# A change to a kernel

A Trainium2 kernel in raw Bass. Each change is traced through the code before it is run; then its result is given, and at the end why.

## The inputs

From the reference program:

~~~python
D_MODEL = 2048
BATCH = 1
SEQ = 256
DEPTH = 1
DEC_BATCH = 8
DEC_SEQ = 4
PAST_LEN = 1024
PAGE_SIZE = 128
A_HEADS = 8
A_DQK = 128
A_DV = 256
A_QK_W = A_HEADS * A_DQK
A_V_W = A_HEADS * A_DV
A_CHUNK = 64
GATE_CAP = 15.0
B_HEADS = 16
B_Q_LORA = 512
B_KV_LORA = 512
B_NOPE = 128
B_ROPE = 64
B_QK = B_NOPE + B_ROPE
B_V = 128
ROPE_THETA = 10000.0
Q_BLOCK = 128
ATTN_SCALE = B_QK ** -0.5
D_FF = 5632
CONV_W = 3
EPS = 1e-6
IN_SPLITS = (A_QK_W, A_QK_W, A_V_W, A_V_W, A_HEADS, A_HEADS, B_Q_LORA, B_KV_LORA, B_ROPE, D_MODEL, D_MODEL)
D_IN = sum(IN_SPLITS)
kernel_name = 'hybrid_mlstm_mla_convffn_step'
~~~

The reference program's inputs, by name, type and shape:

~~~text
x_prompt: float32 [1, 256, 2048]
x_sample: float32 [8, 4, 2048]
cache_kv_latent: float32 [1, 80, 128, 512]
cache_k_rope: float32 [1, 80, 128, 64]
state_mlstm_C: float32 [1, 8, 8, 128, 256]
state_mlstm_n: float32 [1, 8, 8, 128]
state_mlstm_m: float32 [1, 8, 8]
state_conv: float32 [1, 8, 2, 11264]
page_table: int32 [8, 8]
g_attn_norm: float32 [1, 2048]
w_in: float32 [1, 2048, 11344]
b_gates: float32 [1, 16]
g_q_a: float32 [1, 512]
w_uq: float32 [1, 512, 16, 192]
g_qk_nope_q: float32 [1, 128]
g_qk_rope_q: float32 [1, 32]
g_kv_a: float32 [1, 512]
w_uk: float32 [1, 512, 16, 128]
w_uv: float32 [1, 512, 16, 128]
g_qk_nope_k: float32 [1, 128]
g_qk_rope_k: float32 [1, 32]
g_mlstm_out: float32 [1, 2048]
w_branch_a: float32 [1, 2048, 2048]
w_branch_b: float32 [1, 2048, 2048]
w_out: float32 [1, 2048, 2048]
g_ffn_norm: float32 [1, 2048]
w_up: float32 [1, 2048, 11264]
w_conv: float32 [1, 3, 11264]
b_conv: float32 [1, 11264]
w_down: float32 [1, 5632, 2048]
~~~

## The kernel

This version passes the check below. Parts that the changes do not touch are left out, as marked.

~~~python
from contextlib import ExitStack
import math
import numpy as np
import concourse.bass as bass
from concourse import mybir
F32 = mybir.dt.float32
F32R = mybir.dt.float32r
I32 = mybir.dt.int32
ALU = mybir.AluOpType
ACT = mybir.ActivationFunctionType
AX = mybir.AxisListType
P = 128
D = 2048
KC = D // P
S_P, NB, S_S = 256, 8, 4
N_S = NB * S_S
T = S_P + N_S
# ... lines 18 to 21 left out
AH, DQK, DV = 8, 128, 256
BH, QL, KVL, NOPE, ROPE, BV = 16, 512, 512, 128, 64, 128
# ... lines 24 to 33 left out
O_I, O_CQ, O_CKV, O_KR, O_GA, O_GB = 6144, 6160, 6672, 7184, 7248, 9296
GRP = FC // 2
KD = GRP // 2
class At:
    def __init__(self, c, step=0, i=None):
        self.c, self.step, self.i = c, step, i
    def __add__(self, k):
        return At(self.c + k, self.step, self.i)
    def __sub__(self, k):
        return self + (-k)
    def of(self, mul=1, add=0):
        if self.i is None:
            return self.c * mul + add
        return self.i * (self.step * mul) + (self.c * mul + add)
    def div(self, n, add=0, mul=1):
        if self.i is None:
            return (self.c // n + add) * mul
        return self.i * (self.step // n * mul) + (self.c // n + add) * mul
    def mod(self, n):
        return self.c % n
def need(eng, sem, value):
    if isinstance(value, int) and value < 1:
        return
    eng.wait_ge(sem, value)
class Own:
    def __init__(self, sem):
        self.sem, self.count = sem, At(0)
    def step(self, eng, ins):
# ... lines 62 to 70 left out
def constants():
    parts, at, n = [], {}, 0
# ... lines 73 to 78 left out
        at[name] = (n, a.shape[0], a.shape[1])
# ... lines 80 to 115 left out
    first = (at, parts)
    parts, at, n = [], {}, 0
# ... lines 118 to 120 left out
    frm, to = row[:, None], row[None, :]
# ... lines 122 to 124 left out
def build(nc, A, O):
    ctx = ExitStack()
    def sb(stack, name, shape, dt=F32):
        return stack.enter_context(nc.sbuf_tensor(name, shape, dt))
    def lasting(name):
        return ctx.enter_context(nc.semaphore(name))
    phase_sems = []
    def sem(name):
        phase_sems.append(nc.alloc_semaphore(name=name))
        return phase_sems[-1]
# ... lines 135 to 146 left out
    with ctx:
        bank = [ctx.enter_context(nc.psum_tensor(f"bank{i}", [P, 512], F32)) for i in range(8)]
# ... lines 149 to 153 left out
        xnH = sb(ctx, "xnH", [P, KC, T], F32R)
        xnL = sb(ctx, "xnL", [P, KC, T], F32R)
# ... lines 156 to 158 left out
        def arena(name, shape, at, dt=F32):
# ... lines 160 to 180 left out
        def store(eng, dst, src, add=1):
# ... lines 182 to 186 left out
        w_in_v = A["w_in"][0].rearrange("(k p) n -> p k n", p=P)
        wa_v = A["w_branch_a"][0].rearrange("(k p) n -> p k n", p=P)
        wb_v = A["w_branch_b"][0].rearrange("(k p) n -> p k n", p=P)
# ... lines 190 to 195 left out
        w_done = lasting("w_done")
        z_free = [lasting(f"z_free{s}") for s in range(4)]
        def w_load(sp, n, view, col, width=P, k0=0, kc=KC):
            need(sp, w_lo, n.of(1, -3))
            slot = stage[:, n.mod(4), :].rearrange("p (k m) -> p k m", m=P)
            src = view[:, k0:k0 + kc, bass.ds(col, width)]
            sp.dma_start(slot[:, 0:kc, 0:width], src).then_inc(w_landed[n.mod(4)], 16)
        def split_hi(act, n, width=P, kc=KC):
            need(act, w_landed[n.mod(4)], n.div(4, 1, 16))
            need(act, w_done, n.of(1, -1))
            a = stage[:, n.mod(4), :].rearrange("p (k m) -> p k m", m=P)[:, 0:kc, 0:width]
            h = ws["hi"][:, n.mod(2), :].rearrange("p (k m) -> p k m", m=P)[:, 0:kc, 0:width]
            act.activation(h, a, ACT.Copy).then_inc(w_hi, 1)
        def split_lo(dve, n, width=P, kc=KC):
            need(dve, w_hi, n.of(1, 1))
            a = stage[:, n.mod(4), :].rearrange("p (k m) -> p k m", m=P)[:, 0:kc, 0:width]
            h = ws["hi"][:, n.mod(2), :].rearrange("p (k m) -> p k m", m=P)[:, 0:kc, 0:width]
            lo = ws["lo"][:, n.mod(2), :].rearrange("p (k m) -> p k m", m=P)[:, 0:kc, 0:width]
            dve.tensor_tensor(lo, a, h.bitcast(F32), ALU.subtract).then_inc(w_lo, 1)
        def block(pe, n, z, xH, xL, width=P, kc=KC, first=True, last=True, ready=None):
            need(pe, w_hi, n.of(1, 1))
            if first:
                need(pe, z_free[z.mod(4)], z.div(4))
            out = bank[z.mod(4)][0:width, 0:T]
            for k in range(kc):
                if ready is not None:
                    ready(k)
                hi = ws["hi"][:, n.mod(2), k * P:k * P + width]
                pe.matmul(out, hi, xH(k), start=first and k == 0, stop=False)
                pe.matmul(out, hi, xL(k), start=False, stop=False)
            need(pe, w_lo, n.of(1, 1))
            for k in range(kc):
                lo = ws["lo"][:, n.mod(2), k * P:k * P + width]
                mm = pe.matmul(out, lo, xH(k), start=False, stop=last and k == kc - 1)
            mm.then_inc(w_done, 1)
        ws = {"hi": w_hi_t, "lo": w_lo_t}
        N0 = 9
# ... lines 233 to 254 left out
        class Norm:
# ... lines 256 to 261 left out
            def add(self, pe, c):
# ... lines 263 to 281 left out
            def vector(self, dve):
# ... lines 283 to 285 left out
                for c in range(self.n):
                    if self.H is not None:
                        if c >= 2:
                            dve.wait_ge(nm["lo"], self.lo0() + c - 1)
                        dst = self.buf["y"][:, c % 2, :]
                    else:
                        dst = self.src[:, c, :]
# ... lines 293 to 300 left out
            def low(self, dve, c):
                dve.wait_ge(nm["hi"], self.h0 + c + 1)
                dve.tensor_tensor(self.L[:, c, :], self.buf["y"][:, c % 2, :], self.H[:, c, :].bitcast(F32), ALU.subtract).then_inc(nm["lo"], 1)
# ... lines 304 to 311 left out
        GW = 2 * BQK
        QCH, KCH, VCH = 0, BH // 2, BH // 2 + 4
# ... lines 314 to 316 left out
        with ExitStack() as heads:
# ... lines 318 to 397 left out
            with nc.Block() as blk:
                @blk.sync
                def _(sp):
# ... lines 401 to 435 left out
                    def chunk(i):
                        if i < 4:
                            sp.wait_ge(w_lo, N0 + i - 3)
                        else:
                            read(i - 4)
                        view, c0, width = ((uq_v, i * GW, GW) if i < KCH else (uk_v, (i - KCH) * 512, 512) if i < VCH else
                                           (uv_v, (i - VCH) * 512, 512))
                        sp.dma_start(chunk_of(i, width), view[:, :, c0:c0 + width]).then_inc(c_land[slot_of(i)], 16)
# ... lines 444 to 477 left out
                def _(pe):
# ... lines 479 to 550 left out
                    def squares(p):
# ... lines 552 to 557 left out
                        for a in range(2):
                            h = 2 * p + a
                            g, j = h % 4, h // 4
                            at = slice(a * ROPE, (a + 1) * ROPE)
# ... lines 562 to 625 left out
                    for h in range(BH + 3):
# ... lines 627 to 631 left out
                        if h == 1:
# ... lines 633 to 639 left out
                            for a in range(2):
                                at = slice(a * ROPE, (a + 1) * ROPE)
# ... lines 642 to 692 left out
                    def scores(p):
# ... lines 694 to 702 left out
                        for t, (c0, c1) in enumerate(((0, P), (P, 3 * P))):
# ... lines 704 to 706 left out
                            for a in range(2):
                                h = 2 * p + a
                                at = slice(a * ROPE, (a + 1) * ROPE)
# ... lines 710 to 729 left out
                    def step(p):
# ... lines 731 to 751 left out
                def _(act):
# ... lines 753 to 765 left out
                    def high(c):
                        act.wait_ge(x_y, c + 1)
                        act.activation(xnH[:, c, :], y[:, c % 2, :], ACT.Copy).then_inc(x_H, 1)
# ... lines 769 to 783 left out
                    def small(m):
# ... lines 785 to 789 left out
                        dst = cqT if m < 4 else ckvT
# ... lines 791 to 927 left out
                def _(pool):
                    for p in range(PAIRS):
                        for a in range(2):
                            h = 2 * p + a
                            pool.wait_ge(q_sq, h + 1)
                            pool.tensor_copy(smp[:, h, :], sqq[:, h % 4, S_P:]).then_inc(q_smp, 1)
                        pool.wait_ge(q_rsq, p + 1)
                        pool.tensor_copy(sqrS[:, p, :], sqr[:, p % 2, S_P:]).then_inc(q_smp, 1)
                    pool.wait_ge(c_done, PAIRS)
                    for h in range(BH):
                        pool.wait_ge(k_sq, h + 1)
                        pool.tensor_copy(sqkS[:, h, :], sqk[:, h % 4, S_P:]).then_inc(k_smp, 1)
                @blk.vector
                def _(dve):
# ... lines 942 to 956 left out
                    def low(c):
                        dve.wait_ge(x_H, c + 1)
                        dve.tensor_tensor(xnL[:, c, :], y[:, c % 2, :], xnH[:, c, :].bitcast(F32), ALU.subtract).then_inc(x_L, 1)
# ... lines 960 to 1103 left out
        with ExitStack() as ph:
# ... lines 1105 to 1172 left out
            with nc.Block() as blk:
                @blk.sync
                def _(sp):
                    def load(b, j):
                        v = sp.value_load(page[0:1, bass.ds(b.of(NPG, j), 1)], min_val=0, max_val=NPOOL - 1)
                        dst = latf[:, b.mod(2), j]
                        need(sp, f_o, b.of(NJ, j + 1 - 2 * NJ))
                        sp.dma_start(dst[:, 0:KVL], lat_v[bass.ds(v, 1)].rearrange("o p c -> (o p) c")).then_inc(f_in[b.mod(2)][j // HALF], 16)
                        sp.dma_start(dst[:, KVL:], kr_v[bass.ds(v, 1)].rearrange("o p c -> (o p) c")).then_inc(f_in[b.mod(2)][j // HALF], 16)
# ... lines 1182 to 1218 left out
                def _(pe):
# ... lines 1220 to 1227 left out
                    def keys(b, j):
                        a = j % 2
                        pe.wait_ge(f_lo, b.of(NPG, j + 1))
                        for g in range(4):
# ... lines 1232 to 1235 left out
                            for k in range(LC):
                                h, lo = latH[:, a, k * P:(k + 1) * P], latL[:, a, k * P:(k + 1) * P]
# ... lines 1238 to 1241 left out
                    def scores(b, j):
# ... lines 1243 to 1249 left out
                        for k in range(LC):
                            h, lo = latH[:, a, k * P:(k + 1) * P], latL[:, a, k * P:(k + 1) * P]
# ... lines 1252 to 1374 left out
                def _(act):
                    def hi(b, j):
                        act.wait_ge(f_t, b.of(NPG, j + 1))
                        need(act, f_s, b.of(NPG, j - 1))
                        act.activation(sqr[:, j % 2, :], latf[:, b.mod(2), j, KVL:], ACT.Square, accum_out=ssr[:, b.mod(2), j:j + 1])
                        act.activation(latH[:, j % 2, :], bank[4][:], ACT.Copy).then_inc(f_hi, 1)
                        act.activation(rT[:, j % 2, :], bank[7][0:ROPE, 0:P], ACT.Copy).then_inc(f_rt, 1)
# ... lines 1382 to 1442 left out
                def _(dve):
# ... lines 1444 to 1446 left out
                    def lo(b, j):
                        dve.wait_ge(f_hi, b.of(NPG, j + 1))
                        dve.tensor_tensor(latL[:, j % 2, :], bank[4][:], latH[:, j % 2, :].bitcast(F32), ALU.subtract).then_inc(f_lo, 1)
# ... lines 1450 to 1489 left out
                    def total(b):
                        a = b.mod(2)
                        dve.wait_ge(f_ex, b.of(2, 2))
                        dve.tensor_reduce(psums[:, a, :], sc[:, a, 0:NPG, :].rearrange("p j q -> p q j"), AX.X, ALU.add).then_inc(f_p8, 1)
                        dve.wait_ge(f_p8, b.of(1, 1))
                        dve.tensor_tensor(psums[0:N_S, a, :], psums[0:N_S, a, :], sc[0:N_S, a, NPG, :], ALU.add).then_inc(f_ps, 1)
                    def inverse(b, at=6):
                        dve.wait_ge(f_sum, b.of(1, 1))
                        dve.reciprocal(rs[:, b.mod(2):b.mod(2) + 1], bank[at][:, 0:1]).then_inc(f_rs, 1)
                    def out(b):
# ... lines 1500 to 1503 left out
                        dve.tensor_scalar(ol[:], bank[6][:], rs[:, a:a + 1], None, ALU.mult).then_inc(f_ol, 1)
# ... lines 1505 to 1534 left out
                    def gates(j):
                        b6 = bank[6]
                        if j == 0:
                            dve.wait_ge(g_in, 16 * 6)
                            dve.tensor_tensor(g3[:], gate_tok[:], gb[:].unsqueeze(1).broadcast_to([P, 3, 2 * AH]), ALU.add).then_inc(g_cp, 1)
# ... lines 1540 to 1549 left out
                        if j == 2:
# ... lines 1551 to 1554 left out
                            for i in range(2):
                                src, dst = run_s[:, i % 2], run_s[:, 1 - i % 2]
                                dve.tensor_tensor(dst[:, :, 2:], src[:, :, 2:], src[:, :, 1 - i:5 - i], ALU.max)
                                for s in range(4 * i, 4 * i + 4):
                                    src, dst = run[:, s % 2], run[:, 1 - s % 2]
# ... lines 1560 to 1568 left out
                        if j == 4:
# ... lines 1570 to 1579 left out
                            dve.tensor_tensor(dif[0:N_S, 7, :], m0s[:], M[0:N_S, 1, 2, :], ALU.subtract).then_inc(g_cp, 1)
                        if j == 6:
# ... lines 1582 to 1584 left out
                            dve.tensor_tensor(decm[:], dif[0:N_S, 7, :].unsqueeze(1).broadcast_to([N_S, NB, AH]),
                                              C("first_of_b").unsqueeze(2).broadcast_to([N_S, NB, AH]), ALU.mult).then_inc(g_a, 1)
# ... lines 1587 to 1598 left out
                    for g in range(4):
                        if g == 2:
                            lo(At(0), 0)
                        dve.wait_ge(uk_hi, g + 1)
                        dve.tensor_tensor(ukL[:, :, g * GC:(g + 1) * GC], uk_stage(g),
                                          ukH[:, :, g * GC:(g + 1) * GC].bitcast(F32), ALU.subtract).then_inc(uk_lo, 1)
                    dve.wait_ge(f_sn, 1)
                    dve.tensor_tensor(scn[:], bank[5][0:N_S, :].rearrange("p (b h s) -> p b h s", b=NB, h=BH),
                                      rk_new[0:N_S].unsqueeze(1).unsqueeze(3).broadcast_to([N_S, NB, BH, S_S]), ALU.mult).then_inc(f_sn1, 1)
                    dve.wait_ge(f_sn1, 1)
                    dve.tensor_tensor(scn[:], scn[:], new_seen.unsqueeze(2).broadcast_to([N_S, NB, BH, S_S]), ALU.add).then_inc(f_scn, 1)
                    middle, end = batches(batch)
                    with dve.Fori(1, NB // 2 - 1) as i:
# ... lines 1612 to 1617 left out
                    out(At(NB - 1))
                    out_turned(At(NB - 1))
                    dve.wait_ge(f_uv, 2)
                    dve.tensor_copy(ol[:, 0:2 * P], bank[0][:, 0:2 * P]).then_inc(f_hq, 1)
# ... lines 1622 to 1636 stand in the diff
            W = sb(ph, "W", [P, 416])
            sc_ = sb(ph, "sc_m", [P, 4 * P])
            nmr = sb(ph, "nmr", [AH, T])
            qm = sb(ph, "qm", [P, NB, N_S])
# ... lines 1641 to 1652 left out
            H = {x: sem("h_" + x) for x in names}
            c_in = [sem("c_in0"), sem("c_in1")]
            c_out = [sem("c_out0"), sem("c_out1")]
            cp_out = [sem("cp_out0"), sem("cp_out1")]
            seen_t, seen_t_s = C("seen_t"), C("seen_t_s")
            LAST = AH - 1
# ... lines 1659 to 1664 stand in the diff
                with eng.Fori(1, AH // 2 - 1) as i:
                    for s in range(2):
# ... lines 1667 to 1678 stand in the diff
                        sp.dma_start(Cs[:, a, :, 0:DV], A["state_mlstm_C"][0][:, bass.ds(h.of(), 1)].rearrange("b o d v -> d (b o) v")).then_inc(c_in[a], 16)
                        head_load(sp, h, 4)
# ... lines 1681 to 1687 stand in the diff
                    sp.wait_ge(H["fin"], 1)
                    store(sp, O["mlstm_n_p"][0, 0], n_tr[0:AH, :])
                    store(sp, O["mlstm_n_s"][0].rearrange("b h d -> (b h) d"), n_tr[AH:, :])
                    all_stored(sp)
                @blk.tensor
                def _(pe):
                    def step(h, j):
                        a = h.mod(2)
                        if j == 0:
                            read_out(pe, h, 2)
                            need(pe, H["csu"], h.of(NB))
                            for t in range(3):
                                tr = pe.transpose(bank[4][:, t * P:(t + 1) * P], kT_[:, a, t * P:(t + 1) * P], ident)
                            tr.then_inc(H["t"], 1)
                            for t in range(3):
                                tr = pe.transpose(bank[5][:, t * P:(t + 1) * P], vT_[:, 0, t * P:(t + 1) * P], ident)
                            tr.then_inc(H["t"], 1)
                        if j == 1:
                            pe.wait_ge(H["kw"], h.of(3, 3))
                            read_out(pe, h, 3)
                            for t in range(3):
                                tr = pe.transpose(bank[4][:, t * P:(t + 1) * P], vT_[:, 1, t * P:(t + 1) * P], ident)
                            tr.then_inc(H["t"], 1)
                            pe.wait_ge(H["vc0"], h.of(1, 1))
                            pe.matmul(bank[5][:, 0:S_P], kT_[:, a, 0:P], qT_[:, a, 0:S_P], start=True, stop=True)
                            pe.matmul(bank[5][:, S_P:3 * P], kT_[:, a, P:S_P], qT_[:, a, P:S_P], start=True, stop=True)
                            pe.matmul(bank[5][0:N_S, 3 * P:3 * P + N_S], kT_[:, a, S_P:T], qT_[:, a, S_P:], start=True, stop=True)
# ... lines 1715 to 1717 left out
                        if j == 2:
# ... lines 1719 to 1721 left out
                            pe.wait_ge(c_in[a], h.div(2, 1, 16))
# ... lines 1723 to 1742 left out
                        if j >= 4:
# ... lines 1744 to 1748 left out
                            else:
                                pe.wait_ge(H["csu"], h.of(NB, 4))
                            for g in range(4):
                                at = slice(g * N_S, (g + 1) * N_S)
# ... lines 1753 to 1762 stand in the diff
                    pe.wait_ge(H["ncp"], AH)
                    pe.wait_ge(H["nall"], AH)
                    pe.transpose(bank[4][0:AH + NB * AH, 0:P], n_all[:], ident).then_inc(H["t"], 1)
                @blk.scalar
                def _(act):
                    def evac(h, n, j):
                        a = h.mod(2)
                        z = bank[n.mod(4)][:, 0:T]
                        act.wait_ge(w_done, n.of(1, 1))
                        if j == 0:
                            need(act, H["num"], h.of(1, -1))
                            need(act, H["qm"], h.of(1, -1))
                            ins = act.activation(qT_[:, a, :], z, ACT.Copy)
                        elif j == 1:
                            act.activation(kT_[:, a, 0:S_P], z[:, 0:S_P], ACT.Copy, scale=DQK ** -0.5)
                            ins = act.activation(kT_[:, a, S_P:].rearrange("p (g s) -> p g s", g=4), z[:, S_P:].unsqueeze(1).broadcast_to([P, 4, N_S]),
                                                 ACT.Copy, scale=DQK ** -0.5)
                        elif j < 4:
                            need(act, H["t"], h.of(3))
                            act.activation(vT_[:, j - 2, 0:S_P], z[:, 0:S_P], ACT.Copy)
                            ins = act.activation(vT_[:, j - 2, S_P:].rearrange("p (g s) -> p g s", g=4), z[:, S_P:].unsqueeze(1).broadcast_to([P, 4, N_S]), ACT.Copy)
                        else:
                            need(act, H["y"], h.of(2))
                            ins = act.activation(so[:, j - 4, :], z, ACT.Sigmoid)
                        ins.then_inc(z_free[n.mod(4)], 1)
# ... lines 1788 to 1790 left out
                    def step(h, j):
# ... lines 1792 to 1814 left out
                        if j == 3:
                            for c in range(2):
                                act.wait_ge(H["y"], h.of(2, c + 1))
                                act.activation(haH[:, bass.ds(h.of(2, c), 1), :].rearrange("p o t -> p (o t)"), yh[:, c, :], ACT.Copy).then_inc(H["H"], 1)
                            act.wait_ge(H["cp"], h.of(1, 1))
                            act.wait_ge(cp_out[a], h.div(2, 1, 16))
                            act.activation(Cp[:, a, :], bank[6][:, 0:DVE_], ACT.Copy).then_inc(H["cpe"], 1)
                            act.wait_ge(H["cpe"], h.of(1, 1))
                            act.dma_start(O["mlstm_C_p"][0, 0, bass.ds(h.of(), 1)].rearrange("o d v -> (o d) v"), Cp[:, a, 0:DV]).then_inc(cp_out[a], 16)
                            act.activation(n_all[:, bass.ds(h.of(), 1)], Cp[:, a, DV:], ACT.Copy).then_inc(H["nall"], 1)
                        if j == 5:
# ... lines 1826 to 1836 stand in the diff
                        act.wait_ge(c_out[a], 8 * AH)
                        act.wait_ge(cp_out[a], 8 * AH + 16)
                @blk.gpsimd
                def _(pool):
                    def step(h, j):
                        if j == 0:
                            a = h.mod(2)
                            read_out(pool, h, 0)
                            need(pool, H["num"], h.of())
                            pool.tensor_tensor(qm[:], qT_[:, a, S_P:].unsqueeze(1).broadcast_to([P, NB, N_S]),
                                               C("cols_of_b").rearrange("p (b s) -> p b s", b=NB), ALU.mult).then_inc(H["qm"], 1)
                            pool.wait_ge(H["kw"], h.of(3, 3))
                            need(pool, H["cs"], h.of(2))
                            pool.tensor_tensor(km[:], kw[:, 2, :].unsqueeze(1).broadcast_to([P, 2, DQK]),
                                               C("row_of").unsqueeze(2).broadcast_to([P, 2, DQK]), ALU.mult).then_inc(H["km"], 1)
                    def heads_(h, n, blocks, chain):
                        if chain:
                            step(h - 1, 0)
                    head_pairs(pool, heads_)
                @blk.vector
                def _(dve):
                    def step(h, j):
                        a = h.mod(2)
                        col = bass.ds(h.of(), 1)
                        if j == 0:
# ... lines 1862 to 1864 left out
                            for t in range(3):
                                dve.tensor_scalar(kw[:, t, :], bank[4][:, t * P:(t + 1) * P], gwk[:, t, col], None, ALU.mult).then_inc(H["kw"], 1)
                            dve.wait_ge(c_in[a], h.div(2, 1, 16))
                            dve.tensor_copy(Cs[:, a, :, DV:].rearrange("p b o -> p (b o)"), nT[:, :, col].rearrange("p b o -> p (b o)")).then_inc(H["nc"], 1)
                        if j == 1:
                            dve.wait_ge(H["nm"], h.of(1, 1))
                            nm_ = bank[6]
                            dve.scalar_tensor_tensor(W[:, 0:S_P], nm_[:, 0:S_P], ga[:, 0, col], seen_t, ALU.add, ALU.min).then_inc(H["w"], 1)
                            dve.scalar_tensor_tensor(W[:, S_P:3 * P], nm_[:, P:S_P], ga[:, 1, col], seen_t[:, 0:P], ALU.add, ALU.min).then_inc(H["w"], 1)
                            dve.scalar_tensor_tensor(W[0:N_S, 3 * P:], nm_[0:N_S, S_P:T], ga[0:N_S, 2, col], seen_t_s, ALU.add, ALU.min).then_inc(H["w"], 1)
                            dve.wait_ge(H["ex"], h.of(2, 2))
                            dve.tensor_tensor(sc_[:, 0:3 * P], bank[5][:, 0:3 * P], W[:, 0:3 * P], ALU.mult).then_inc(H["sc"], 1)
                            dve.tensor_tensor(sc_[0:N_S, 3 * P:].rearrange("p (g s) -> p g s", g=4),
                                              bank[5][0:N_S, 3 * P:3 * P + N_S].unsqueeze(1).broadcast_to([N_S, 4, N_S]),
                                              W[0:N_S, 3 * P:].unsqueeze(1).broadcast_to([N_S, 4, N_S]), ALU.mult).then_inc(H["sc"], 1)
                        if j == 2:
                            dve.wait_ge(H["ds"], h.of(1, 1))
                            dve.tensor_tensor(ns[:], bank[7][:, 0:DVE_], dws[:], ALU.add).then_inc(H["dn"], 1)
                            dve.wait_ge(H["dn"], h.of(7, 1))
                            srcs = (bank[4], bank[6], ns)
                            for t in range(3):
                                dve.tensor_scalar(dn[:, t:t + 1], srcs[t][:, DV:DVE_], -1.0, gem[:, t, col], ALU.mult, ALU.max).then_inc(H["dn"], 1)
# ... lines 1887 to 1892 left out
                            for t in range(3):
                                dve.tensor_scalar(hn[:, t, :], srcs[t][:, 0:DV], dn[:, t:t + 1], None, ALU.mult).then_inc(H["hn"], 1)
# ... lines 1895 to 1897 left out
                            for t in range(3):
                                dve.tensor_scalar(hn[:, t, :], hn[:, t, :], ssm[:, t:t + 1], None, ALU.mult).then_inc(H["hs"], 1)
                        if j == 3:
                            for c in range(2):
# ... lines 1902 to 1904 left out
                                dve.scalar_tensor_tensor(yh[:, c, :], bank[4 + c][:, 0:T], vec[:, bass.ds(h.of(2, G_ML + c), 1)], so[:, c, :],
                                                         ALU.mult, ALU.mult).then_inc(H["y"], 1)
                            for c in range(2):
                                dve.wait_ge(H["H"], h.of(2, c + 1))
                                at = bass.ds(h.of(2, c), 1)
                                dve.tensor_tensor(haL[:, at, :].rearrange("p o t -> p (o t)"), yh[:, c, :],
                                                  haH[:, at, :].rearrange("p o t -> p (o t)").bitcast(F32), ALU.subtract).then_inc(H["L"], 1)
                        if j >= 4:
                            dve.wait_ge(H["cs"], h.of(2, j - 3))
                            for g in range(4):
                                b = 4 * (j - 4) + g
                                c_ = Cs[:, a, b, :]
                                dve.scalar_tensor_tensor(c_, c_, decb[:, b, col], bank[4 + g][:, 0:DVE_], ALU.mult, ALU.add).then_inc(H["csu"], 1)
                        if j == 5:
                            dve.wait_ge(H["csu"], h.of(NB, NB))
# ... lines 1920 to 1929 stand in the diff
                    dve.memset(ssm[:], 1.0).then_inc(H["one"], 1)
                    dve.wait_ge(H["one"], 3)
                    for a in range(2):
                        dve.memset(Cp[:, a, :], 0.0).then_inc(cp_out[a], 16)
                    head_pairs(dve, heads_)
# ... lines 1935 to 1946 stand in the diff
            w_load(sp, c + (N_O + m), wo_v, c.of(P, m * P))
        def chunk_loop(eng, body, n, per):
# ... lines 1949 to 2039 stand in the diff
        CR = 2 * NB + CW + 1
        QF = 2 * FC // 8
        EXT = 2 + S_P + NB * (2 + S_S)
        CE = EXT - 2
        NX = GRP - KC
        PER_G = 2 * GRP + 2 * KC
        cv = sb(ctx, "cv", [P, 2 * FC, CR + 2])
        axH = sb(ctx, "axH", [P, NX, T], F32R)
        axL = sb(ctx, "axL", [P, NX, T], F32R)
        rin = nc.alloc_sbuf_tensor_at("rin", [CR, 2, QF * P], F32, offset=nc.sbuf_base - 8 * NX * T)
        xb = sb(ctx, "xb", [P, 2, T])
        e = sb(ctx, "e", [P, 2, 2, EXT])
        cc = sb(ctx, "cc", [P, 2, 2, EXT])
        sqs = nc.alloc_sbuf_tensor_at("sqs", [P, 3, T], F32, offset=nc.sbuf_base - 16 * EXT)
        acc = sqs[:, 2, :]
        sg = sb(ctx, "sg_f", [P, 2, CE])
        a32 = sb(ctx, "a32", [P, 2, T])
        rb = sb(ctx, "rb_f", [P, T])
        cvo, yb, yl = out_rows[:, 0:18 * P].rearrange("p (r m) -> p r m", m=P), out_rows[:, 18 * P:24 * P], out_rows[:, 24 * P:30 * P]
        yb, yl = (b.rearrange("p (t m) -> p t m", t=3) for b in (yb, yl))
        rin_in, r_t, r_ev = [sem("rin_in0"), sem("rin_in1")], sem("r_t"), sem("r_ev")
        xb_in = [sem("xb_in0"), sem("xb_in1")]
        n_H, n_L, n_sq, n_acc, n_sum, n_rt, n_r = (sem("fn_" + x) for x in ("H", "L", "sq", "acc", "sum", "rt", "r"))
        (u_zero, u_prev, u_new, u_id, u_cv, u_sg, u_g, u_a, u_H, u_L) = (
            sem("u_" + x) for x in ("zero", "prev", "new", "id", "cv", "sg", "g", "a", "H", "L"))
        c_t, c_ev, c_out, y_t, y_ev, y_out, y_last, y_mid = (sem(x) for x in ("cv_t", "cv_ev", "cv_out", "y_t", "y_ev", "y_out", "y_last", "y_mid"))
# ... lines 2066 to 2069 left out
        def up_at(g, j, m):
            return At(N_U + PER_G * g + 2 * j.c + m, 2 * j.step, j.i)
        def down_at(g, c, m):
            return At(N_U + PER_G * g + 2 * GRP + 2 * c.c + m, 2 * c.step, c.i)
        def up_count(g, j, m):
            return At(2 * GRP * g + 2 * j.c + m, 2 * j.step, j.i)
        def conv_row(g, j, m):
            return j.of(1, g * GRP + m // 2 + m % 2 * FC)
        def up_load(sp, g, j, m):
            w_load(sp, up_at(g, j, m), up_v, j.of(P, (g * GRP + m // 2) * P + m % 2 * FF))
        def down_load(sp, g, c, m):
            w_load(sp, down_at(g, c, m), down_v, c.of(P, m // 2 * P), k0=g * GRP + m % 2 * KD, kc=KD)
# ... lines 2082 to 2100 left out
        with nc.Block() as blk:
            @blk.sync
            def _(sp):
# ... lines 2104 to 2111 left out
                for c in range(KC):
# ... lines 2113 to 2116 left out
                    if c >= 2:
                        n = At(N_O + c - 2)
                        sp.wait_ge(z_free[n.mod(4)], n.div(4, 1))
# ... lines 2120 to 2147 left out
            def _(pe):
# ... lines 2149 to 2160 left out
                def first_block(n):
# ... lines 2162 to 2164 left out
                    for k in range(KC):
                        pe.wait_ge(n_L, k + 1)
                        hi = ws["hi"][:, n.mod(2), k * P:(k + 1) * P]
# ... lines 2168 to 2173 left out
                    for k in range(KC):
                        lo = ws["lo"][:, n.mod(2), k * P:(k + 1) * P]
# ... lines 2176 to 2234 left out
            def _(act):
# ... lines 2236 to 2239 left out
                def high(c):
                    n = At(N_O + c)
                    act.wait_ge(z_free[n.mod(4)], n.div(4, 1))
                    act.activation(xnH[:, c, :], hT[:, c, :], ACT.Copy, scale=vec[:, G_FFN + c:G_FFN + c + 1]).then_inc(n_H, 1)
                    need(act, n_acc, c - 1)
                    act.activation(sqs[:, c % 2, :], hT[:, c, :], ACT.Square).then_inc(n_sq, 1)
# ... lines 2246 to 2315 left out
            def _(pool):
# ... lines 2317 to 2350 left out
            def _(dve):
# ... lines 2352 to 2356 left out
                def low(c):
                    dve.wait_ge(n_H, c + 1)
                    dve.scalar_tensor_tensor(xnL[:, c, :], hT[:, c, :], vec[:, G_FFN + c:G_FFN + c + 1], xnH[:, c, :].bitcast(F32),
                                             ALU.mult, ALU.subtract).then_inc(n_L, 1)
# ... lines 2361 to 2373 left out
                for g in range(2):
                    def up(j, beyond=False):
                        for m in range(4):
# ... lines 2377 to 2393 left out
                            if m % 2:
                                k = At(GRP * g + j.c + a, j.step, j.i)
                                gate, val = cc[:, 0, a, :], cc[:, 1, a, :]
# ... lines 2397 to 2406 left out
                    def down(c):
                        for m in range(4):
# ... lines 2409 to 2411 left out
                            h_ = chunk(hT, c + m // 2)
# ... lines 2413 to 2429 left out
def kernel(**inputs):
# ... lines 2431 to 2434 left out
    for name, value in inputs.items():
        a = np.ascontiguousarray(value)
        arrays[f"in_{name}_dram"] = a
        ins[name] = nc.dram_tensor(f"in_{name}_dram", a.shape, mybir.dt.from_np(a.dtype), kind="ExternalInput").ap()
# ... lines 2439 to 2443 left out
~~~

## The check

Each version is built for the chip and then run in the instruction-level simulator with its race detector on. The run must end, and the outputs must be finite and agree with the reference within bounds. A version can fail by a data race, a semaphore race, a deadlock, NaN or inf, wrong values, a read of memory that it has not written, or a refusal by the build. The simulator fills memory that was never written with NaN and refuses most reads of bytes that still belong to an earlier tile.

## Change 1, to the kernel above

~~~diff
--- before.py
+++ after.py
@@ -1622,15 +1622,21 @@
                     split_lo(dve, At(N0))
         kept.close()
         recycle()
-        def branch_load(sp, c, m, n0, view, gate):
-            w_load(sp, At(n0 + 2 * c.c + m, 2 * c.step, c.i), w_in_v if m % 2 else view, c.of(P, m // 2 * P + (gate if m % 2 else 0)))
+        N_A = N0 + 6 * AH
+        GATES = 8
+        def a_load(sp, i):
+            c, gate = (i, True) if i < GATES else (i - GATES, False) if i < 2 * GATES else (i // 2, i % 2 == 1)
+            w_load(sp, At(N_A + i), w_in_v if gate else wa_v, c * P + (O_GA if gate else 0))
         haH = sb(ctx, "haH", [P, KC, T], F32R)
         haL = sb(ctx, "haL", [P, KC, T], F32R)
+        hT = sb(ctx, "hT", [P, KC, T])
+        late = nc.sbuf_base - 4 * (KC - GATES) * T
+        assert 8 * T + 48 * P <= 4 * (KC - GATES) * T
         DVE_ = DV + 1
         with ExitStack() as ph:
-            qT_ = sb(ph, "qT_m", [P, 2, T])
-            kT_ = sb(ph, "kT_m", [P, 2, 3 * P])
-            vT_ = sb(ph, "vT_m", [P, 2, 3 * P])
+            qT_ = nc.alloc_sbuf_tensor_at("qT_m", [P, 2, T], F32, offset=late)
+            kT_ = nc.alloc_sbuf_tensor_at("kT_m", [P, 2, 3 * P], F32, offset=late + 8 * T)
+            vT_ = nc.alloc_sbuf_tensor_at("vT_m", [P, 2, 3 * P], F32, offset=late + 8 * T + 24 * P)
             so = sb(ph, "so", [P, 2, T])
             kw = sb(ph, "kw", [P, 3, DQK])
             vt = sb(ph, "vt", [P, 3, DVE_ + 1])
@@ -1659,6 +1665,8 @@
             def read_out(eng, h, j):
                 n = At(N0 + 6 * h.c + j, 6 * h.step, h.i)
                 eng.wait_ge(z_free[n.mod(4)], n.div(4, 1))
+            def steps(h):
+                return GATES if h.i is None and h.c == AH else 6
             def head_pairs(eng, body):
                 body(At(0), At(N0), True, False)
                 body(At(1), At(N0 + 6), True, True)
@@ -1667,12 +1675,14 @@
                         body(At(s, 2, i), At(N0 + 6 * s, 12, i), True, True)
                 body(At(LAST - 1), At(N0 + 6 * (LAST - 1)), True, True)
                 body(At(LAST), At(N0 + 6 * LAST), True, True)
-                body(At(AH), None, False, True)
+                body(At(AH), At(N_A), True, True)
             with nc.Block() as blk:
                 @blk.sync
                 def _(sp):
                     def heads_(h, n, blocks, chain):
-                        if not blocks:
+                        if h.i is None and h.c == AH:
+                            for m in range(4, GATES + 4):
+                                a_load(sp, m)
                             return
                         a = h.mod(2)
                         need(sp, c_out[a], h.div(2, 0, 16))
@@ -1681,7 +1691,7 @@
                         head_load(sp, h, 5)
                         for m in range(4):
                             if n.i is None and h.c == LAST:
-                                branch_load(sp, At(0), m, N0 + 6 * AH, wa_v, O_GA)
+                                a_load(sp, m)
                             else:
                                 head_load(sp, h + 1, m)
                     head_pairs(sp, heads_)
@@ -1753,10 +1763,10 @@
                                 mm = pe.matmul(bank[4 + g][:, 0:DVE_], km[at, i, :], vt[at, 2, 0:DVE_], start=True, stop=True)
                             mm.then_inc(H["cs"], 1)
                     def heads_(h, n, blocks, chain):
-                        for j in range(6):
+                        for j in range(steps(h)):
                             if blocks:
                                 block(pe, n + j, n + j, lambda k: xnH[:, k, :], lambda k: xnL[:, k, :])
-                            if chain:
+                            if chain and j < 6:
                                 step(h - 1, j)
                     pe.wait_ge(xn_back, 32)
                     head_pairs(pe, heads_)
@@ -1826,11 +1836,15 @@
                             act.wait_ge(H["csu"], h.of(NB, NB))
                             act.dma_start(O["mlstm_C_s"][0][:, bass.ds(h.of(), 1)].rearrange("b o d v -> d (b o) v"), Cs[:, a, :, 0:DV]).then_inc(c_out[a], 16)
                     def heads_(h, n, blocks, chain):
-                        for j in range(6):
+                        for j in range(steps(h)):
                             if blocks:
                                 split_hi(act, n + (j + 1))
-                                evac(h, n + j, j)
-                            if chain:
+                                if h.i is None and h.c == AH:
+                                    act.wait_ge(w_done, N_A + j + 1)
+                                    act.activation(hT[:, j, :], bank[(N_A + j) % 4][:, 0:T], ACT.Sigmoid).then_inc(z_free[(N_A + j) % 4], 1)
+                                else:
+                                    evac(h, n + j, j)
+                            if chain and j < 6:
                                 step(h - 1, j)
                     head_pairs(act, heads_)
                     for a in range(2):
@@ -1920,10 +1934,10 @@
                             dve.tensor_copy(n_all[:, AH:].rearrange("p (b h) -> p b h", h=AH)[:, :, col].rearrange("p b o -> p (b o)"),
                                             Cs[:, a, :, DV:].rearrange("p b o -> p (b o)")).then_inc(H["ncp"], 1)
                     def heads_(h, n, blocks, chain):
-                        for j in range(6):
+                        for j in range(steps(h)):
                             if blocks:
                                 split_lo(dve, n + (j + 1))
-                            if chain:
+                            if chain and j < 6:
                                 step(h - 1, j)
                     dve.memset(vt[:, :, DV:], 1.0).then_inc(H["one"], 1)
                     dve.memset(dn[:], 1.0).then_inc(H["one"], 1)
@@ -1935,12 +1949,9 @@
                     dve.wait_ge(H["t"], 3 * AH + 1)
                     dve.tensor_copy(n_tr[:], bank[4][0:AH + NB * AH, 0:P]).then_inc(H["fin"], 1)
         recycle()
-        hT = sb(ctx, "hT", [P, KC, T])
-        N_A = N0 + 6 * AH
         N_B = N_A + 2 * KC
         N_O = N_B + 2 * KC
         N_U = N_O + KC
-        HC = 2
         def chunk(t, c):
             return t[:, bass.ds(c.of(), 1), :].rearrange("p o t -> p (o t)")
         def out_load(sp, c, m):
@@ -1949,91 +1960,123 @@
             with eng.Fori(0, n // per - 1) as i:
                 body(At(0, per, i))
             body(At(n - per))
-        def branch(n0, view, gate, first, next_load, prelude, tag):
-            with ExitStack() as ph:
-                sg = sb(ph, "sg" + tag, [P, 2, T])
-                br = sb(ph, "br" + tag, [P, 2, T])
-                b_m, b_a, b_h, b_l = (sem(x + tag) for x in ("b_m", "b_a", "b_h", "b_l"))
-                pieces = prelude(ph)
-                def at(c, m):
-                    return At(n0 + 2 * c.c + m, 2 * c.step, c.i)
-                with nc.Block() as blk:
-                    @blk.sync
-                    def _(sp):
-                        pieces["sync"](sp)
-                        def body(c):
-                            for m in range(4):
-                                if c.i is None and c.c == KC - 2:
-                                    next_load(sp, m)
-                                else:
-                                    branch_load(sp, c + 2, m, n0, view, gate)
-                        chunk_loop(sp, body, KC, 2)
-                    @blk.tensor
-                    def _(pe):
-                        pieces["tensor"](pe)
-                        def body(c):
-                            for m in range(4):
-                                H_, L_ = (xnH, xnL) if m % 2 else (haH, haL)
-                                block(pe, at(c, m), at(c, m), lambda k: H_[:, k, :], lambda k: L_[:, k, :])
-                        chunk_loop(pe, body, KC, 2)
-                    @blk.scalar
-                    def _(act):
-                        pieces["scalar"](act)
-                        def body(c):
-                            for m in range(4):
-                                split_hi(act, at(c, m + 1))
-                                if m % 2:
-                                    n = at(c, m)
-                                    act.wait_ge(w_done, n.of(1, 1))
-                                    need(act, z_free[at(c, m - 1).mod(4)], at(c, m - 1).div(4))
-                                    act.activation(sg[:, m // 2, :], bank[n.mod(4)][:, 0:T], ACT.Sigmoid).then_inc(z_free[n.mod(4)], 1)
-                        chunk_loop(act, body, KC, 2)
-                        if not first:
-                            for c in range(KC):
-                                act.wait_ge(b_a, c + 1)
-                                act.activation(haH[:, c, :], hT[:, c, :], ACT.Copy).then_inc(b_h, 1)
-                    @blk.vector
-                    def _(dve):
-                        pieces["vector"](dve)
-                        def body(c):
-                            for m in range(4):
-                                split_lo(dve, at(c, m + 1))
-                                if m % 2:
-                                    z, g = at(c, m - 1), at(c, m)
-                                    dve.wait_ge(z_free[g.mod(4)], g.div(4, 1))
-                                    dst = chunk(hT, c + m // 2) if first else br[:, m // 2, :]
-                                    dve.tensor_tensor(dst, bank[z.mod(4)][:, 0:T], sg[:, m // 2, :], ALU.mult).then_inc(z_free[z.mod(4)], 1)
-                                    if not first:
-                                        dve.wait_ge(z_free[z.mod(4)], z.div(4, 1))
-                                        h_ = chunk(hT, c + m // 2)
-                                        dve.tensor_tensor(h_, h_, br[:, m // 2, :], ALU.add).then_inc(b_a, 1)
-                        chunk_loop(dve, body, KC, 2)
-                        if not first:
-                            for c in range(KC):
-                                dve.wait_ge(b_h, c + 1)
-                                dve.tensor_tensor(haL[:, c, :], hT[:, c, :], haH[:, c, :].bitcast(F32), ALU.subtract).then_inc(b_l, 1)
         hbs = ctx.enter_context(ExitStack())
+        hbH = sb(hbs, "hbH", [P, BH, T], F32R)
         hb = sb(hbs, "hb", [P, BH, T])
-        hb_in, hb_h, hb_l = sem("hb_in"), sem("hb_h"), sem("hb_l")
-        def fetch(ph):
-            def load(sp):
+        hbL = nc.alloc_sbuf_tensor_at("hbL", [P, BH, T], F32R, offset=nc.sbuf_base - 4 * BH * T)
+        sg = sb(hbs, "sg", [P, 2, T])
+        br = sb(hbs, "br", [P, 2, T])
+        hb_in, hb_h, hb_l, b_a, b_h, b_l = (sem(x) for x in ("hb_in", "hb_h", "hb_l", "b_a", "b_h", "b_l"))
+        HB_PIECES = [(2, 0, 3), (3, 3, 6), (4, 6, 9), (5, 9, 12), (6, 12, 14), (7, 14, 16)]
+        def at_a(c, m):
+            return At(N_A + 2 * c.c + m, 2 * c.step, c.i)
+        def at_b(c, m):
+            return At(N_B + 2 * c.c + m, 2 * c.step, c.i)
+        def a_bodies(eng, body):
+            with eng.Fori(GATES // 2, KC // 2) as i:
+                body(At(0, 2, i))
+        def b_bodies(eng, body):
+            body(At(0))
+            with eng.Fori(1, KC // 2) as i:
+                body(At(0, 2, i))
+        with nc.Block() as blk:
+            @blk.sync
+            def _(sp):
                 for s in range(2):
                     sp.wait_ge(e_st[s], 16 * (BH // 4 + 1 - s))
                 sp.dma_start(hb[:], hb_dram).then_inc(hb_in, 16)
-            return {"sync": load,
-                    "tensor": lambda pe: None, "scalar": lambda act: None, "vector": lambda dve: None}
-        branch(N_A, wa_v, O_GA, True, lambda sp, m: branch_load(sp, At(0), m, N_B, wb_v, O_GB), fetch, "_a")
-        def attention_parts(ph):
-            def hi(act):
-                act.wait_ge(hb_in, 16)
-                for q in range(0, BH, HC):
-                    act.activation(haH[:, q:q + HC, :], hb[:, q:q + HC, :], ACT.Copy).then_inc(hb_h, 1)
-            def lo(dve):
-                for q in range(0, BH, HC):
-                    dve.wait_ge(hb_h, q // HC + 1)
-                    dve.tensor_tensor(haL[:, q:q + HC, :], hb[:, q:q + HC, :], haH[:, q:q + HC, :].bitcast(F32), ALU.subtract).then_inc(hb_l, 1)
-            return {"sync": lambda sp: None, "tensor": lambda pe: pe.wait_ge(hb_l, BH // HC), "scalar": hi, "vector": lo}
-        branch(N_B, wb_v, O_GB, False, lambda sp, m: out_load(sp, At(0), m), attention_parts, "_b")
+                for i in range(GATES + 4, 2 * KC):
+                    a_load(sp, i)
+                for c in range(KC):
+                    for m in range(2):
+                        w_load(sp, At(N_B + 2 * c + m), w_in_v if m else wb_v, c * P + (O_GB if m else 0))
+                for m in range(4):
+                    out_load(sp, At(0), m)
+            @blk.tensor
+            def _(pe):
+                for i in range(GATES):
+                    n = At(N_A + GATES + i)
+                    block(pe, n, n, lambda k: haH[:, k, :], lambda k: haL[:, k, :])
+                def pair_a(c):
+                    for m in range(4):
+                        H_, L_ = (xnH, xnL) if m % 2 else (haH, haL)
+                        block(pe, at_a(c, m), at_a(c, m), lambda k: H_[:, k, :], lambda k: L_[:, k, :])
+                a_bodies(pe, pair_a)
+                pe.wait_ge(hb_l, len(HB_PIECES))
+                def pair_b(c):
+                    for m in range(4):
+                        H_, L_ = (xnH, xnL) if m % 2 else (hbH, hbL)
+                        block(pe, at_b(c, m), at_b(c, m), lambda k: H_[:, k, :], lambda k: L_[:, k, :])
+                b_bodies(pe, pair_b)
+            @blk.scalar
+            def _(act):
+                for i in range(GATES):
+                    split_hi(act, At(N_A + GATES + i + 1))
+                    for j, q0, q1 in HB_PIECES:
+                        if j == i:
+                            act.wait_ge(hb_in, 16)
+                            act.activation(hbH[:, q0:q1, :], hb[:, q0:q1, :], ACT.Copy).then_inc(hb_h, 1)
+                def gate(n, m):
+                    act.wait_ge(w_done, n.of(1, 1))
+                    act.activation(sg[:, m // 2, :], bank[n.mod(4)][:, 0:T], ACT.Sigmoid).then_inc(z_free[n.mod(4)], 1)
+                def pair_a(c):
+                    for m in range(4):
+                        split_hi(act, at_a(c, m + 1))
+                        if m % 2:
+                            z = at_a(c, m - 1)
+                            need(act, z_free[z.mod(4)], z.div(4))
+                            gate(at_a(c, m), m)
+                a_bodies(act, pair_a)
+                def high(q):
+                    act.wait_ge(b_a, q.of(1, 1))
+                    act.activation(chunk(haH, q), chunk(hT, q), ACT.Copy).then_inc(b_h, 1)
+                def pair_b(c):
+                    for m in range(4):
+                        split_hi(act, at_b(c, m + 1))
+                        if m % 2:
+                            z = at_b(c, m - 1)
+                            need(act, z_free[z.mod(4)], z.div(4))
+                            gate(at_b(c, m), m)
+                        elif m or c.c or c.i is not None:
+                            high(c + (m // 2 - 1))
+                b_bodies(act, pair_b)
+                high(At(KC - 1))
+            @blk.vector
+            def _(dve):
+                for i in range(GATES):
+                    n = At(N_A + GATES + i)
+                    split_lo(dve, n + 1)
+                    for j, (p, q0, q1) in enumerate(HB_PIECES):
+                        if p == i:
+                            dve.wait_ge(hb_h, j + 1)
+                            dve.tensor_tensor(hbL[:, q0:q1, :], hb[:, q0:q1, :], hbH[:, q0:q1, :].bitcast(F32), ALU.subtract).then_inc(hb_l, 1)
+                    dve.wait_ge(w_done, n.of(1, 1))
+                    dve.tensor_tensor(hT[:, i, :], bank[n.mod(4)][:, 0:T], hT[:, i, :], ALU.mult).then_inc(z_free[n.mod(4)], 1)
+                def pair_a(c):
+                    for m in range(4):
+                        split_lo(dve, at_a(c, m + 1))
+                        if m % 2:
+                            z, g = at_a(c, m - 1), at_a(c, m)
+                            dve.wait_ge(z_free[g.mod(4)], g.div(4, 1))
+                            dve.tensor_tensor(chunk(hT, c + m // 2), bank[z.mod(4)][:, 0:T], sg[:, m // 2, :], ALU.mult).then_inc(z_free[z.mod(4)], 1)
+                a_bodies(dve, pair_a)
+                def low(q):
+                    dve.wait_ge(b_h, q.of(1, 1))
+                    dve.tensor_tensor(chunk(haL, q), chunk(hT, q), chunk(haH, q).bitcast(F32), ALU.subtract).then_inc(b_l, 1)
+                def pair_b(c):
+                    for m in range(4):
+                        split_lo(dve, at_b(c, m + 1))
+                        if m % 2:
+                            z, g = at_b(c, m - 1), at_b(c, m)
+                            dve.wait_ge(z_free[g.mod(4)], g.div(4, 1))
+                            dve.tensor_tensor(br[:, m // 2, :], bank[z.mod(4)][:, 0:T], sg[:, m // 2, :], ALU.mult).then_inc(z_free[z.mod(4)], 1)
+                            dve.wait_ge(z_free[z.mod(4)], z.div(4, 1))
+                            h_ = chunk(hT, c + m // 2)
+                            dve.tensor_tensor(h_, h_, br[:, m // 2, :], ALU.add).then_inc(b_a, 1)
+                        elif m or c.c or c.i is not None:
+                            low(c + (m // 2 - 1))
+                b_bodies(dve, pair_b)
+                low(At(KC - 1))
         hbs.close()
         def attention_ready(pe, c, k):
             return
~~~

### Trace

1. The diff in order.
- Loads: `branch_load` becomes `a_load` over `N_A+i`. Order: 8 gates, 8 values, then value/gate pairs.
- `hT` is allocated before the mLSTM phase. `qT_`, `kT_`, `vT_` go at `late`, inside it.
- `steps`: body `At(AH)` gets blocks, eight of them.
- Sync: the LAST body loads a_load 0..3, the AH body 4..11.
- PE, Activation and Vector loops: `steps(h)`, with chain only for j<6. Activation writes Sigmoid to `hT[:, j]`.
- `branch` and its two Blocks are replaced by one Block with `hbH`, `hb`, `hbL`, `sg`, `br`, semaphores hb_in, hb_h, hb_l, b_a, b_h, b_l, and new loops on four engines.

2. Overlay of `qT_` and the rest. T=288, so a chunk is 1152 bytes. `late` is the end of `hT` less 9216, the start of chunk 8. qT_ takes 2304, kT_ 3072 and vT_ 3072, 8448 in all, below 9216, at offsets 0, 2304 and 5376, which do not overlap. The gate results written beside them are chunks 0..7. Chunks 8..15 are first written under the name `hT` by pair_a, in the next Block, and each is written before it is read. The overlay is disjoint in space or time.

3. Load numbering. N_A=9+48=57. i=0..7 gives the gates for c=i, i=8..15 the values for c=i-8. i=16 gives c=8, a value, and i=17 the gate for 8. Last: i=31, c=15, gate. PE uses xn for N_A..N_A+7, ha for N_A+8..15, then alternates ha on even m. In pair_a, `Fori(4, 8)` has an exclusive end, as `chunk_loop` (0..6 plus a last body) shows. i=4 gives n=57+16=73=N_A+16, c=8; i=7 gives c=14 and n up to N_A+31. Weights and operands agree.

4. Stage and weight buffers over the Block edge. Load N_A+11 needs w_lo ≥ N_A+8. Vector in the AH body ends with `split_lo(N_A+8)`, making w_lo N_A+9. Load N_A+12 needs N_A+9, already there. Activation stops after `split_hi(N_A+8)` and the new Block starts at N_A+9. PE stops after block N_A+7 and resumes with N_A+8. No number is skipped or repeated.

5. Can the AH body deadlock? At j, Activation does split_hi(N_A+j+1), which needs block N_A+j-1 done, then waits for w_done N_A+j+1, then runs step(7,j). PE runs block j before step(7,j), the same order as in earlier heads. Block N_A+4 needs z_free[61%4=1] ≥ 15: blocks 1,5,..,57 make 15 increments, the last being the gate of j=0. Sync issues loads 4..11 before it waits for `fin`, so the wait for the drain of head 7 does not hold them back. No cycle.

6. Does z_free mix increments from two engines? Bank 2 receives Vector's increment for N_A+13=70, then Activation's for N_A+17=74. PE's block 74 waits for z_free[2] ≥ 18, which includes 70's, and Activation's gate waits for w_done of 74. The two are ordered. Bank 1 moves from Activation (N_A+4=61) to Vector (N_A+8=65) through block 65's wait in the same way.

7. Value blocks. Vector at i waits for w_done N_A+9+i, reads the bank and `hT[:, i]`, and writes `hT[:, i]`. The gate was written in the previous Block, which has ended. One operand is PSUM and one SBUF, legal. Block N_A+12 waits for the increment at i=0, so no bank is overwritten while read.

8. `hbL` in the bytes of `hb`. `sbuf_base` just after `hb` less 4·16·288=18432 is `hb`'s start. Pieces 0-3, 3-6, 6-9, 9-12, 12-14, 14-16 cover all sixteen. Does the difference destroy data that Activation still needs? Activation copies piece j and raises hb_h; Vector waits for hb_h ≥ j+1 and subtracts each element onto its own address. Later pieces are other bytes. The Trainium skill warns of partly overlapping operands in 2-port modes; here the overlap is exact, and a two-input operation has no 2-port mode. PE waits for hb_l ≥ 6, the number of pieces. The DMA is ordered by hb_in then hb_h.

9. Cycle through the pieces? At i=2 Activation issues split_hi(N_A+11), waits for hb_in, copies. Sync issued `hb` first, after the e_st waits, which are for earlier stores. Vector at i=2 does split_lo(N_A+11), then waits for hb_h 1. PE's block N_A+10 needs w_lo N_A+11, given at i=1. It advances.

10. `sg` reuse. Activation waits for z_free of the value bank to reach z.div(4), so block z-4's product is done. For chunk 8 this is N_A+12; for chunk 10, N_A+16, the product that read sg[0]. The first pair of b waits for N_A+28's product. Closed by that `need`.

11. Interleaved `high`/`low`. Body 0: m=0 skips; m=2 gives high(0), needing b_a ≥ 1 from Vector's m=1. Vector's m=1 needs Activation's gate at m=1, issued before high(0). i=1: m=0 gives q=At(-1,2,i)=1, needing b_a ≥ 2 from body 0's m=3; m=2 gives q=2 and b_a ≥ 3. Last body i=7: q=13 and 14, then q=15 outside with b_a ≥ 16. Vector's low(q) waits for b_h q+1 from high at the same m. All sixteen appear once, with no circular wait.

12. Does `high` overwrite `haH` under PE? PE reads ha last in block N_A+30. high(0) follows b_a, which follows w_done of N_B+2, and PE completes in order. pair_b reads hbH/hbL and xn, so ha is free. The Trainium skill says Vector's drain does not make a same-engine read-after-write safe. Here `low` reads hT after b_a, Activation, b_h. The add reads `br` after a wait on its product's z_free increment, and hT products from pair_a are covered by later PE waits. `br[0]` is rewritten only after low of its chunk.

13. Loads for b: N_B+2c+m, with columns c·P or O_GB+c·P, match at_b. out_load N_O+3 needs w_lo N_O; the last split_lo(N_O) gives N_O+1. The next phase starts there as before.

14. Space. The new Block adds hbH, hb, sg and br, 18432+18432+2304+2304=41472 bytes over the five ctx tensors; the final phase adds about 39200 over the same. The mLSTM phase grows by 18432-8448=9984. The lasting total is in left-out lines, so a refusal stays possible but is not shown. The source buffers of the e_st stores are also left out.

15. Weighing: no printed line yields a certain or possible fault. The riskiest new access is Vector's write of `hbL` over `hb`, closed by `dve.wait_ge(hb_h, j + 1)` and the exact overlap. The forecast is a pass, with the unseen space total as the main remaining doubt.

Verdict before the run: it passes the check (chance of passing: 77 in 100).

### Result

The version passed the check. It also gave the right result on a Trainium2 chip.

## Why change 1 passed

A near version read memory that it had not written, or went out of bounds:

~~~text
RuntimeError: Attempt to read data for sbuf tensor hT (id: 116) accessed memory that's potentially conflicting with
  - early_gates (line 128, 
~~~

From that version to this one:

~~~diff
--- before.py
+++ after.py
@@ -1630,10 +1630,12 @@
         haH = sb(ctx, "haH", [P, KC, T], F32R)
         haL = sb(ctx, "haL", [P, KC, T], F32R)
+        hT = sb(ctx, "hT", [P, KC, T])
+        late = nc.sbuf_base - 4 * (KC - GATES) * T
+        assert 8 * T + 48 * P <= 4 * (KC - GATES) * T
         DVE_ = DV + 1
         with ExitStack() as ph:
-            early = sb(ph, "early_gates", [P, GATES, T])
-            qT_ = sb(ph, "qT_m", [P, 2, T])
-            kT_ = sb(ph, "kT_m", [P, 2, 3 * P])
-            vT_ = sb(ph, "vT_m", [P, 2, 3 * P])
+            qT_ = nc.alloc_sbuf_tensor_at("qT_m", [P, 2, T], F32, offset=late)
+            kT_ = nc.alloc_sbuf_tensor_at("kT_m", [P, 2, 3 * P], F32, offset=late + 8 * T)
+            vT_ = nc.alloc_sbuf_tensor_at("vT_m", [P, 2, 3 * P], F32, offset=late + 8 * T + 24 * P)
             so = sb(ph, "so", [P, 2, T])
             kw = sb(ph, "kw", [P, 3, DQK])
@@ -1840,5 +1842,5 @@
                                 if h.i is None and h.c == AH:
                                     act.wait_ge(w_done, N_A + j + 1)
-                                    act.activation(early[:, j, :], bank[(N_A + j) % 4][:, 0:T], ACT.Sigmoid).then_inc(z_free[(N_A + j) % 4], 1)
+                                    act.activation(hT[:, j, :], bank[(N_A + j) % 4][:, 0:T], ACT.Sigmoid).then_inc(z_free[(N_A + j) % 4], 1)
                                 else:
                                     evac(h, n + j, j)
@@ -1948,5 +1950,4 @@
                     dve.tensor_copy(n_tr[:], bank[4][0:AH + NB * AH, 0:P]).then_inc(H["fin"], 1)
         recycle()
-        hT = sb(ctx, "hT", [P, KC, T])
         N_B = N_A + 2 * KC
         N_O = N_B + 2 * KC
~~~

The easiest place to break is the gate tile that crosses a Block and an allocation scope. Activation writes chunks 0 to 7 by `act.activation(hT[:, j, :], ...)` during the last mLSTM steps. Vector reads them in the next Block by `bank[n.mod(4)][:, 0:T], hT[:, i, :], ALU.mult`. What keeps this right is `hT = sb(ctx, "hT", [P, KC, T])` before the mLSTM `ExitStack`: writer and reader use one live tensor.

The near version wrote `early[:, j, :]`, a tensor of `ph`, and created `hT` only after that stack had closed. Its message says a read of `hT` met memory "potentially conflicting with" `early_gates`. The reader was likely the same Vector multiply. The rule comes from the task's check and the message: for most reads, bytes must be written under the tensor that reads them.

Moving `hT` forward meant placing `qT_`, `kT_` and `vT_` over its chunks 8 to 15. They take 8448 of 9216 bytes. `pair_a` first writes those chunks as `hT` in the next Block, before `pair_b` reads them, so the same refusal does not arise there.

The trace in hindsight. The forecast was right. Step 2 decided the overlay and step 7 the gates carried over the Block; together they close the fault of the near version, though neither states the name rule for chunks 0 to 7. Recounted: N_A is 57; the overlay offsets are 0, 2304 and 5376; bank 1 has 15 increments before block 61 and bank 2 has 18 before block 74; six pieces cover 16 heads; `high` and `low` each take all 16 chunks. Step 14 left the space total and the e_st source buffers open, since their lines are left out; its 39200 also rests on the unprinted CW. The run settles that the build has room and that the check finds no fault there.

To carry over. When a result must outlive the scope it is computed in, check that the writer and the later reader name the same live tensor, and that anything placed over its unused part is rewritten under that name before it is read.
